# A change to a kernel

A Trainium2 kernel in raw Bass. Each change is traced through the code before it is run; then its result is given, and at the end why.

## The inputs

From the reference program:

~~~python
D_MODEL = 1024
BATCH = 1
SEQ = 512
DEPTH = 2
DEC_BATCH = 8
DEC_SEQ = 16
PAST_LEN = 256
CHUNK = 64
N_A_LAYERS = DEPTH // 2
N_B_LAYERS = DEPTH - N_A_LAYERS
MLSTM_INNER = 2 * D_MODEL
MLSTM_HEADS = 4
MLSTM_HEAD_DIM = MLSTM_INNER // MLSTM_HEADS
QKV_BLOCK = 4
CONV_WIDTH = 4
MLA_HEADS = 8
QK_NOPE_DIM = 128
QK_ROPE_DIM = 64
V_HEAD_DIM = 128
KV_LORA_RANK = 256
Q_LORA_RANK = 384
MLA_GATE_WIDTH = MLA_HEADS * V_HEAD_DIM
MLA_SCALE = 1.0 / math.sqrt(QK_NOPE_DIM + QK_ROPE_DIM)
ROPE_BASE = 10000.0
Q_BLOCK = 128
EPS = 1e-6
kernel_name = "yoco_mlstm_mla_stream_step"
~~~

The reference program's inputs, by name, type and shape:

~~~text
x_prompt: float32 [1, 512, 1024]
x_sample: float32 [8, 16, 1024]
state_mlstm_C: float32 [1, 8, 4, 512, 512]
state_mlstm_n: float32 [1, 8, 4, 512]
state_mlstm_m: float32 [1, 8, 4]
state_mlstm_conv: float32 [1, 8, 3, 2048]
cache_mla_ckv: float32 [8, 256, 256]
cache_mla_kpe: float32 [8, 256, 64]
a_norm_w: float32 [1, 1024]
a_w_in: float32 [1, 1024, 4096]
a_conv_w: float32 [1, 4, 2048]
a_conv_b: float32 [1, 2048]
a_w_q: float32 [1, 512, 4, 4]
a_w_k: float32 [1, 512, 4, 4]
a_w_v: float32 [1, 512, 4, 4]
a_w_gates: float32 [1, 6144, 8]
a_b_gates: float32 [1, 8]
a_outnorm_w: float32 [1, 2048]
a_skip: float32 [1, 2048]
a_w_out: float32 [1, 2048, 1024]
kv_norm_w: float32 [1024]
kv_w_dkv: float32 [1024, 320]
kv_latent_norm_w: float32 [256]
kv_w_uk: float32 [256, 8, 128]
kv_w_uv: float32 [256, 8, 128]
b_norm_w: float32 [1, 1024]
b_w_in: float32 [1, 1024, 1408]
b_q_norm_w: float32 [1, 384]
b_w_uq: float32 [1, 384, 1536]
b_w_out: float32 [1, 1024, 1024]
final_norm_w: float32 [1024]
~~~

## The kernel

This version passes the check below. Parts that the changes do not touch are left out, as marked.

~~~python
import math
from contextlib import ExitStack
import concourse.bass as bass
from concourse import mybir
F32 = mybir.dt.float32
BF16 = mybir.dt.bfloat16
ACT = mybir.ActivationFunctionType
ALU = mybir.AluOpType
AX_X = mybir.AxisListType.X
P = 128
SEQ, STREAMS, STEP, PAST = 512, 8, 16, 256
T = SEQ + STREAMS * STEP
TT = T // P
NP = SEQ // P
HALF = T // 2
D = 1024
KD = D // P
INNER = 2 * D
NI = INNER // P
HEADS, HD = 4, 512
KH = HD // P
TAPS = 4
# ... lines 23 to 27 left out
LAT, ROPE, QLORA = 256, 64, 384
RT, QT = LAT // P, QLORA // P
AH = 8
PAIRS = AH // 2
# ... lines 32 to 34 left out
FAR = -1e30
SLOTS = 4
CS = 4
STEPS = 2 * KH
# ... lines 39 to 63 left out
    def value(self, ahead=0):
# ... lines 65 to 74 left out
    def up(self, sem, step=1):
        self.tally(sem, step).k += 1
        return step
    def skip(self, sem, n=1, step=1):
        self.tally(sem, step).k += n
    def all(self, sem, ahead=0, step=1):
        t = self.tally(sem, step)
        v = t.value(ahead)
        return v if t.j is not None or v > 0 else None
    def next(self, sem, step=1):
        v = self.all(sem, 1, step)
        self.skip(sem, 1, step)
        return v
# ... lines 88 to 101 left out
def program(nc, i, o):
    with ExitStack() as ctx:
# ... lines 104 to 110 left out
        work = [pb("work_a", 1024), pb("work_b", 1024)]
        bank = [pb(f"bank_{n}", 512) for n in range(4)]
# ... lines 113 to 117 left out
        def halves(buf):
            return buf[:, :].rearrange("p (a b) -> p a b", a=2)[:, :, 0:HALF]
        def two(ap):
            return ap.rearrange("p (a b) -> p a b", a=2)
        def sb(name, shape, dt=F32):
            return ctx.enter_context(nc.sbuf_tensor(name, shape, dt))
        ident = sb("ident", [P, P])
# ... lines 125 to 136 left out
        arena = sb("arena", [P, ARENA])
# ... lines 138 to 148 left out
        def take(*dims):
            return shaped(cut(math.prod(dims)), dims)
        def take16(*dims):
            return shaped(cut(math.prod(dims) // 2).bitcast(BF16), dims)
        class Buffers:
            def __init__(self, stage, fill, free, bfill, bfree):
                def raised(what, which):
                    return {n: sem(f"{stage}_{what}_{n}") for n in which}
                self.fill, self.free = raised("work_filled", fill), raised("work_emptied", free)
                self.bfill, self.bfree = raised("bank_filled", bfill), raised("bank_emptied", bfree)
        A = Buffers("A", (0, 1), (0, 1), (0, 2), (0, 2))
        G = Buffers("G", (0, 1), (), (0, 2, 3), (0,))
        C = Buffers("C", (0, 1), (0, 1), (), ())
        Dd = Buffers("D", (), (), (0,), ())
        Dd.fill, Dd.free = C.fill, C.free
        E = Buffers("E", (0, 1), (0, 1), range(4), range(4))
        F = Buffers("F", (0, 1), (0, 1), (), ())
        O = Buffers("O", (0, 1), (0, 1), (), ())
        H = Buffers("H", (0, 1), (), (2, 3), (2, 3))
        names = """const_in ones_ready squares root normed tap0 conv_done xcs_ready xc_kept tail_kept
# ... lines 169 to 186 stand in the diff
         pv_mm, norm_done, turn_mm, turn_out, pc_mm, pc_out, y_added) = (sem(n) for n in names)
        x_in = [sem(f"x_in{n}") for n in range(4)]
        w_in = [sem(f"weights_in{n}") for n in range(SLOTS)]
# ... lines 190 to 258 left out
        bmask = take(STREAMS + 2)
# ... lines 260 to 262 left out
        parity = take(2, P)
        later = take(2, P)
# ... lines 265 to 275 left out
        gate = take(KD, T)
        og = gate
        ckv = take(RT, T)
# ... lines 279 to 295 stand in the diff
        osT = take(RT, AH, STREAMS, STEP)
        q0 = top[0]
        csq = take(QT, T)
        top[0] = q0
        qs = take(3, STREAMS, AH, STEP)
# ... lines 301 to 305 left out
        pairw = take(17, P)
        uq = pairw[:, 0:9].rearrange("p (a b) c -> p a b c", a=3)
        uk = pairw[:, 9:13].rearrange("p (a b) c -> p a b c", a=2)
        ukt = pairw[:, 13:17].rearrange("p (a b) c -> p a b c", a=2)
# ... lines 310 to 318 stand in the diff
        out_sq = [take(SEQ) for _ in range(2)]
        sample_sq = take(KD, P)
        warm = take(1)
        area[0] = xb.rearrange("p a b -> p (a b)")
        top[0] = 0
        keys = [take(10, P) for _ in range(2)] + [keys_c]
# ... lines 325 to 348 left out
        def query_place(h):
            return PROJ * h + (KH if h else PROJ)
        def key_kept(h, j):
# ... lines 352 to 357 stand in the diff
            return xin[s][:, PROMPT_X:XPW].rearrange("p (b w) -> p b w", w=HIST + STEP)[:, :, tap:tap + n]
        @block.sync
        def _(sp):
# ... lines 361 to 367 left out
            sp.dma_start(vec[:], i["vec"]).then_inc(vec_in, c.up(vec_in, 16))
# ... lines 369 to 372 left out
            for dst, name in [(wv_c, "wv"), (wk_c[:], "wk"), (bdmask[:], "bdmask")]:
                sp.dma_start(dst, i[name]).then_inc(base_in, c.up(base_in, 16))
            for dst, name in [(hist, "hist"), (wq_c[:], "wq"), (gqkv, "gqkv"), (ident[:], "ident")]:
                sp.dma_start(dst, i[name]).then_inc(const_in, c.up(const_in, 16))
            first_weights(2)
            first_weights(3)
            for dst, name in ((rowc[0:HEADS], "rows"), (n_t, "n0"), (bmask, "bmask"), (parity, "parity"), (later, "later"), (wq_rep, "wq_rep")):
                sp.dma_start(dst, i[name]).then_inc(misc_in, c.up(misc_in, 16))
# ... lines 381 to 413 left out
            def stage_b(h):
                for n in range(STEPS):
# ... lines 416 to 428 left out
                    if n == 1:
                        if h:
                            sp.wait_ge(y_ready, 2 * h)
                        sp.dma_start(zh, chunks(z_dram, h, slice(0, T))).then_inc(hz_in, 16)
                    if n == 6:
# ... lines 434 to 437 left out
                        else:
                            sp.dma_start(x1, i["x"]).then_inc(x1_in, c.up(x1_in, 16))
# ... lines 440 to 442 left out
            for dst, src in ((o["s_n"], n_t), (o["p_n"], p_n), (o["m"], m_out[0:HEADS])):
                sp.dma_start(dst, src).then_inc(out_done, c.up(out_done, 16))
            for s in range(CS):
                sp.wait_ge(c_out[s], 16 * HEADS * STEPS // CS)
            for s in range(2):
# ... lines 448 to 454 stand in the diff
                    load_weight((m + 1) * SLOTS + 2 * NI + s, s, C.fill[s // 2] if s % 2 == 0 else None)
            c.rounds(KD // 2, stage_c)
            at = 2 * NI + 2 * KD + SLOTS
            load_weight(at + 0, 0, Dd.fill[0])
            load_weight(at + 1, 1, Dd.fill[1])
            load_weight(at + 2, 2, Dd.fill[0])
            sp.dma_start(pairw, i["pairw"][0]).then_inc(pair_in, c.up(pair_in, 16))
# ... lines 462 to 466 left out
            sp.wait_ge(kpe_ready, c.next(kpe_ready))
            sp.dma_start(o["kpe"], kpe[0:ROPE]).then_inc(out_done, c.up(out_done, 16))
            load_weight(at + 6, 2, Dd.fill[0])
            load_weight(at + 7, 3, Dd.fill[1])
            for p in range(PAIRS - 1):
                sp.wait_ge(pair_done, c.next(pair_done))
                sp.dma_start(pairw, i["pairw"][p + 1]).then_inc(pair_in, c.up(pair_in, 16))
# ... lines 474 to 499 left out
        def _(pe):
            c = Counts(pe)
            mm = nc.tensor.matmul
            def tokens(buf, lhs, rhs, first, last):
                for a in range(2):
                    done = mm(halves(buf)[:, a, :], lhs, rhs[:, a * HALF:(a + 1) * HALF], start=first, stop=last)
                return done
# ... lines 507 to 583 left out
            def project_keys(h):
                ahead = len(key_ring(h))
# ... lines 586 to 628 left out
            def scores(h, t):
                if t == 0:
                    pe.wait_ge(q_out, (KH + 1) * (h + 1))
                    pe.wait_ge(k_kept, KH * (h + 1))
                    if h:
                        pe.wait_ge(bc_out, h + 1)
                        pe.wait_ge(small_out, 2 * h)
                if h and t >= 2:
                    pe.wait_ge(score_out, TT * h + t - 1)
                q0 = t * P
                for q in range(KH):
                    last = mm(score_bank(h, t), k_t[:, q, q0:q0 + P], xc[:, h * KH + q, q0:q0 + WID[t]],
                              start=q == 0, stop=q == KH - 1)
                    if q == KH - 1:
                        last.then_inc(score_mm, 1)
                    if t == 0:
                        old_sum(h, q)
                    elif h and t >= 2 and t - 2 + q < NP:
                        key_sum(t - 2, t - 2 + q)
# ... lines 648 to 682 left out
            def step(h, n, turns):
# ... lines 684 to 688 left out
                for g in range(4):
                    rows = slice(32 * g, 32 * g + 32)
# ... lines 691 to 705 left out
                for g in range(4):
                    rows = slice(32 * g, 32 * g + 32)
                    mm(bank[g][:, :], kz[h % 2][rows, par, q, :], v_s[h % 2][rows], start=True, stop=True,
                       tile_position=(32 * g, 0)).then_inc(upd_mm, 1)
# ... lines 710 to 717 left out
            def turn(h, t, steps):
                pe.wait_ge(norm_done, TT * h + t + 1)
                pe.wait_ge(upd_done, 4 * steps - 3)
                if TT * h + t:
                    pe.wait_ge(turn_out, TT * h + t)
                for q in range(KH):
                    last = nc.tensor.transpose(bank[0][:, q * P:(q + 1) * P], hn[t % 2][:, q * P:(q + 1) * P], ident[:])
                last.then_inc(turn_mm, 1)
# ... lines 726 to 826 left out
            last.then_inc(Dd.fill[0], c.up(Dd.fill[0]))
            c.skip(Dd.free[0])
            pe.wait_ge(squares_summed, c.next(squares_summed))
# ... lines 830 to 832 left out
            last.then_inc(G.bfill[2], c.up(G.bfill[2]))
# ... lines 834 to 838 left out
            def mean_square(sq_tiles, n):
                for k in range(n):
                    pe.wait_ge(squares, c.next(squares))
                    for a in range(2):
                        last = mm(bank[a][:, 0:HALF], ones_f[:], sq_tiles[:, k, a * HALF:(a + 1) * HALF],
                                  start=k == 0, stop=k == n - 1)
                last.then_inc(G.bfill[3], c.up(G.bfill[3]))
            project(Dd, 1, weights(1), xk, KD)
            project(Dd, 0, weights(2), xk, KD)
            pe.wait_ge(normed, c.all(normed, ahead=KD))
# ... lines 849 to 857 stand in the diff
            mean_square(csq, QT)
            project(Dd, 1, weights(3), xb, KD)
            pe.wait_ge(root, c.next(root))
            pe.wait_ge(lat_ready, c.next(lat_ready))
            for r in range(RT):
                last = nc.tensor.transpose(bank[0][:, r * P:(r + 1) * P], ckv[:, r, SEQ:T], ident[:])
            last.then_inc(Dd.bfill[0], c.up(Dd.bfill[0]))
            pe.wait_ge(kpe_ready, c.next(kpe_ready))
            pe.wait_ge(cq_ready, c.next(cq_ready))
            pe.wait_ge(Dd.free[0], c.all(Dd.free[0]))
            pe.wait_ge(Dd.free[1], c.all(Dd.free[1]))
# ... lines 869 to 874 stand in the diff
                for r in range(RT):
                    mm(bank[s][:, 0:PAST], qb[s][:, r, :], own[:, 2 * r:2 * r + 2, :], start=r == 0, stop=False)
                mm(bank[s][:, 0:PAST], qb[s][:, 2, :], own[:, 4:6, :], start=False, stop=True)
                for r in range(RT):
                    mm(bank[s][:, PAST:PAST + P], qb[s][:, r, :], ckv[:, r, SEQ:T], start=r == 0, stop=False)
                mm(bank[s][:, PAST:PAST + P], qb[s][:, 2, :], kpe[:, SEQ:T], start=False, stop=False)
                mm(bank[s][:, PAST:PAST + P], ones16[0:1, :], own_keys[0:1, b, :],
                                    start=False, stop=True).then_inc(E.bfill[s], c.up(E.bfill[s]))
# ... lines 883 to 888 left out
            def out_calls(n):
                for _ in range(n):
                    t, k = next(out_order)
                    w = t % 2
                    if k == 0:
                        if t < SLOTS:
                            slot = (2 + t) % SLOTS
                            pe.wait_ge(w_in[slot], c.next(w_in[slot], step=16))
                        else:
                            pe.wait_ge(out_w_in, 16 * (KD - SLOTS))
                        if (due := c.all(O.free[w])) is not None:
                            pe.wait_ge(O.free[w], due)
# ... lines 901 to 908 stand in the diff
                        last.then_inc(O.fill[w], c.up(O.fill[w]))
                        c.skip(O.free[w])
            def stage_e(p):
                pe.wait_ge(pair_in, c.next(pair_in, step=16))
                project(E, 0, lambda k: uq[:, 0, k, :], cq, QT)
                if p:
                    pe.wait_ge(gate_out, c.all(gate_out))
                project(E, 1, lambda k: uq[:, 1, k, :], cq, QT)
                project(E, 0, lambda k: uq[:, 2, k, :], cq, QT)
                for a in range(2):
                    w = 1 - a
                    pe.wait_ge(E.free[w], c.all(E.free[w]))
                    for r in range(RT):
                        last = mm(work[w][:, 0:SEQ], uk[:, a, r, :], ckv[:, r, 0:SEQ], start=r == 0, stop=r == RT - 1)
# ... lines 923 to 929 stand in the diff
                    for r in range(RT):
                        last = mm(work[0][:, t * 2 * P:(t + 1) * 2 * P], ckv[:, r, t * P:(t + 1) * P],
# ... lines 932 to 975 stand in the diff
                def gate_tiles(k_all):
                    for at in k_all:
                        r, k = divmod(at, KD)
                        slot = (2 * p + r) % SLOTS
                        if k == 0:
                            pe.wait_ge(w_in[slot], c.next(w_in[slot], step=16))
                            if r == 0:
                                pe.wait_ge(E.free[1], c.all(E.free[1]))
                            else:
                                pe.wait_ge(gate_out, c.all(gate_out))
                        last = tokens(work[1], ring[:, slot, k, :], xb[:, k, :], k == 0, k == KD - 1)
# ... lines 987 to 1011 stand in the diff
                s = b % 2
                pe.wait_ge(prob_ready, c.next(prob_ready))
                pe.wait_ge(E.bfree[2 + s], c.all(E.bfree[2 + s]))
                for q in range(3):
                    last = nc.tensor.transpose(bank[2 + s][:, q * P:(q + 1) * P], pexp_f[s][:, q * P:(q + 1) * P], ident[:])
                last.then_inc(E.bfill[2 + s], c.up(E.bfill[2 + s]))
                c.skip(E.bfree[2 + s])
            def sample_outputs(b):
                s = b % 2
                pe.wait_ge(E.bfree[2 + s], c.all(E.bfree[2 + s]))
                if (due := c.all(F.free[s])) is not None:
                    pe.wait_ge(F.free[s], due)
# ... lines 1024 to 1073 left out
        def _(act):
# ... lines 1075 to 1165 left out
            def weights(h):
# ... lines 1167 to 1171 left out
                for t in range(NP - 1):
                    a_s = cols[:, 0, t, h:h + 1]
                    raised = exp_ready if t == NP - 2 else act_own
# ... lines 1175 to 1193 left out
            def turned(h, t):
                act.wait_ge(turn_mm, TT * h + t + 1)
                if h and t in (0, NP):
                    act.wait_ge(y_ready, 2 * h - 1 if t == 0 else 2 * h)
                for q in range(KH):
                    raised = turn_out if q == KH - 1 else act_own
                    on = V_ON + h * KH + q
                    op = nc.scalar.activation(h_t[:, q, t * P:(t + 1) * P], bank[0][:, q * P:(q + 1) * P], ACT.Copy,
                                              scale=vec[:, on:on + 1])
                    op.then_inc(raised, c.up(raised))
# ... lines 1204 to 1260 left out
            def first_gate(r):
                act.wait_ge(Dd.fill[r], c.next(Dd.fill[r]))
                op = nc.scalar.activation(two(gate[:, r, :]), halves(work[r]), ACT.Silu)
                op.then_inc(Dd.free[r], c.up(Dd.free[r]))
# ... lines 1265 to 1276 left out
            act.wait_ge(Dd.bfill[0], c.next(Dd.bfill[0]))
            nc.scalar.activation(kv_tok, bank[0][:, 0:LAT], ACT.Copy).then_inc(tok_ready, c.up(tok_ready))
            def exponentials(bufs, b, out, n):
                act.wait_ge(max_ready, c.next(max_ready))
                op = nc.scalar.activation(out, bank[b][:, 0:n], ACT.Exp, bias=nmx[:, b:b + 1], scale=ASCALE,
# ... lines 1282 to 1288 stand in the diff
                    act.wait_ge(gate_out, c.all(gate_out))
                    for a in range(2):
                        tile = gate[:, 2 * p + a, :]
                        nc.scalar.activation(tile, tile, ACT.Silu).then_inc(gate_ready, c.up(gate_ready))
                def keep_gate(r):
                    if p == PAIRS - 1:
                        return
                    act.wait_ge(gate_mm, c.next(gate_mm))
                    op = nc.scalar.activation(two(gate[:, 2 * p + 2 + r, :]), halves(work[1]), ACT.Copy)
                    op.then_inc(gate_out, c.up(gate_out))
                act.wait_ge(E.fill[0], c.next(E.fill[0]))
# ... lines 1300 to 1326 stand in the diff
                s = b % 2
                if (due := c.all(F.fill[s])) is not None:
                    act.wait_ge(F.fill[s], due)
                act.wait_ge(E.bfill[2 + s], c.next(E.bfill[2 + s]))
                op = nc.scalar.activation(pts[s].rearrange("p a b -> p (a b)"), bank[2 + s][:, 0:3 * P], ACT.Copy)
                op.then_inc(E.bfree[2 + s], c.up(E.bfree[2 + s]))
                c.skip(F.fill[s])
            def square_out(t):
# ... lines 1335 to 1337 left out
                dst = out_sq[t % 2] if t else out_sum
                nc.scalar.activation(dst, x1[:, t, 0:SEQ], ACT.Square).then_inc(out_squared, c.up(out_squared))
# ... lines 1340 to 1366 left out
        def _(dve):
# ... lines 1368 to 1380 left out
            def add_square(k):
                dve.wait_ge(squares, c.next(squares))
                raised = squares_summed if k == KD - 1 else dve_own
# ... lines 1384 to 1415 left out
            def stage_a(j):
                for s in range(2):
# ... lines 1418 to 1433 left out
                    for tap in range(1, TAPS):
# ... lines 1435 to 1438 left out
                        raised = conv_done if tap == TAPS - 1 else dve_own
# ... lines 1440 to 1449 left out
                    for q, (slot, ready, out) in enumerate(((vs, vs_ready, v_out), (ks, ks_ready, k_out))):
# ... lines 1451 to 1456 left out
                        for m, (t, b) in enumerate(parts):
                            raised = ready if m else dve_own
# ... lines 1459 to 1464 left out
                        for m, (t, b) in enumerate(parts):
                            raised = A.bfree[2 * q] if m else dve_own
# ... lines 1467 to 1563 left out
            def stream_queries(h):
                dve.wait_ge(q_out, (KH + 1) * (h + 1))
                dve.wait_ge(dve_own, c.all(dve_own))
                for par in range(2):
                    raised = qm_ready if par else dve_own
# ... lines 1569 to 1571 left out
            def weight_args(h):
                if h:
                    dve.wait_ge(pv_mm, TT * h - 1)
                for t in range(TT):
                    raised = dmax_ready if t == TT - 1 else dve_own
# ... lines 1577 to 1633 left out
            def add_skip(h, part, tile):
                dve.wait_ge(turn_out, TT * h + tile + 1)
                for q in range(KH):
                    n = h * KH + q
                    raised = y_added if q == KH - 1 else dve_own
# ... lines 1639 to 1680 left out
            dve.wait_ge(x1_in, c.next(x1_in, step=16))
            for s in range(CS):
                dve.wait_ge(c_out[s], 16 * HEADS * STEPS // CS)
            def stage_c(m):
                for s in range(2):
# ... lines 1686 to 1688 left out
                    v.tensor_tensor(x, x, halves(work[s]), ALU.add).then_inc(C.free[s], c.up(C.free[s]))
# ... lines 1690 to 1694 left out
            for n, dst in enumerate((ckv[:, 0, :], ckv[:, 1, :], pe_raw)):
                w = n % 2
                dve.wait_ge(Dd.fill[w], c.next(Dd.fill[w]))
                op = v.tensor_tensor(two(dst), halves(work[w]), two(rstd[:]), ALU.mult)
                op.then_inc(Dd.free[w], c.up(Dd.free[w]))
                for k in range(4 * n, min(4 * n + 4, KD)):
                    scale_norm(xb, x1, V_BN, rstd[:], k, normed)
# ... lines 1702 to 1729 stand in the diff
                op.then_inc(max_ready, c.up(max_ready))
            def probabilities(bufs, b, rows):
                dve.wait_ge(bufs.bfree[b], c.next(bufs.bfree[b]))
# ... lines 1733 to 1762 stand in the diff
                    raised = (pair_done, dve_own, dve_own, E.free[1])[n]
                    op = v.tensor_copy(qs[:, r, :, p * 2 + a, :], own_tiles(work[1][:, n * P:(n + 1) * P]))
                    op.then_inc(raised, c.up(raised))
                def outputs(a):
                    if p == 0:
                        dve.wait_ge(Dd.free[a], KD // 2 + 4)
                    else:
                        dve.wait_ge(gate_ready, c.next(gate_ready))
                    dve.wait_ge(E.fill[0], c.next(E.fill[0]))
# ... lines 1772 to 1788 stand in the diff
            def add_out(t):
                w = t % 2
                dve.wait_ge(O.fill[w], c.next(O.fill[w]))
                x = x1[:, t, 0:SEQ]
                op = v.tensor_tensor(x, x, work[1][:, w * SEQ:(w + 1) * SEQ], ALU.add)
# ... lines 1794 to 1810 left out
            for g in range(2):
                dve.wait_ge(E.bfill[g], c.next(E.bfill[g]))
# ... lines 1813 to 1841 left out
        def _(pool):
# ... lines 1843 to 1849 left out
            for n in range(NI):
                for q, w in enumerate((wv_c, wk_s[:, 0:NI])):
                    op = g.tensor_tensor(basis[:, q, n, 0:P].rearrange("p (a b) -> p a b", b=4), bdmask[:],
                                         w[:, n].unsqueeze(1).to_broadcast([P, 32, 4]), ALU.mult)
                    raised = basis_ready if q else pool_own
# ... lines 1855 to 1877 left out
            def head_basis(h):
                if h:
                    pool.wait_ge(proj_mm, PROJ * h)
                for n, (out, w) in enumerate(((bdk, wk_s), (bdq, wq_c))):
                    for q in range(KH):
                        raised = bd_ready if n == 1 and q == KH - 1 else pool_own
# ... lines 1884 to 1895 left out
            def add_k(h, t):
                if t == 1:
                    pool.wait_ge(kw_ready, 6 * (h + 1))
                    first = kh[:, :, 0, :]
                else:
                    pool.wait_ge(pool_own, c.all(pool_own))
                    first = kwsum
                raised = kwsum_ready if t == NP - 1 else pool_own
# ... lines 1904 to 1929 left out
            c.skip(squares_summed)
            for k in range(1, KD):
                pool.wait_ge(squares, c.next(squares))
                raised = squares_summed if k == KD - 1 else pool_own
# ... lines 1934 to 1945 stand in the diff
                op = g.tensor_tensor(out_sum, out_sum, out_sq[t % 2], ALU.add)
                op.then_inc(out_summed, c.up(out_summed))
                pool.wait_ge(out_summed, c.all(out_summed))
def _tiles(a, k):
    return a.reshape(k, P, -1).transpose(1, 0, 2)
def _lay_out(np, x):
    f = np.float32
    at = lambda name: np.asarray(x[name])
    tokens = np.concatenate([at("x_prompt").reshape(SEQ, D), at("x_sample").reshape(STREAMS * STEP, D)])
# ... lines 1955 to 1980 left out
    rows = np.concatenate([bg.T, np.zeros((HEADS, 1), f), at("state_mlstm_m")[0].T, keep, reset,
                           np.eye(HEADS, dtype=f)], axis=1)
    token = np.arange(P)
    stream_of = token // STEP
    after = token[:, None] > token[None, :]
    other = stream_of[:, None] != stream_of[None, :]
    later = np.stack([after, after | other], axis=1).astype(f) * f(-FAR)
    parity = np.broadcast_to((stream_of % 2)[None, None, :] == np.arange(2)[None, :, None], (P, 2, P)).astype(f)
    bmask = np.concatenate([stream_of[:, None] == np.arange(STREAMS)[None, :],
                            (stream_of % 2)[:, None] == np.arange(2)[None, :]], axis=1).astype(f)
    c0 = at("state_mlstm_C")[0].transpose(1, 0, 3, 2).reshape(HEADS, 4, 2, KH, P, HD)
    c0 = c0.transpose(0, 2, 3, 4, 1, 5).reshape(HEADS * STEPS, P, 4, HD)
    n0 = at("state_mlstm_n")[0].reshape(STREAMS, HEADS, KH, P).transpose(3, 1, 2, 0)
    half = ROPE // 2
    pos = np.concatenate([np.arange(SEQ), PAST + np.tile(np.arange(STEP), STREAMS)]).astype(f)
    inv = f(10000.0) ** (-np.arange(half, dtype=f) / f(half))
# ... lines 1997 to 2011 stand in the diff
    kpe_t = np.concatenate([kpe_c, kpe_c], axis=2).transpose(0, 2, 1).reshape(STREAMS, P, 2, P)
# ... lines 2013 to 2023 stand in the diff
_OUT = {"y": (P, KD, T), "ckv": (P, RT, T), "kpe": (ROPE, T), "conv": (P, NI, 1 + STREAMS, HIST),
        "s_c": (HEADS * STEPS, P, 4, HD), "p_c": (HEADS * KH, P, HD), "s_n": (P, HEADS, KH, STREAMS),
        "p_n": (P, HEADS, KH), "m": (HEADS, 1 + STREAMS)}
def kernel(**inputs):
    import numpy as np
# ... lines 2029 to 2037 left out
    y, ckv, kpe, conv, s_c, p_c, s_n, p_n, m = (np.asarray(r[f"out_{n}"]) for n in
# ... lines 2039 to 2041 left out
    kpe = kpe.T
# ... lines 2043 to 2053 left out
~~~

## The check

Each version is built for the chip and then run in the instruction-level simulator with its race detector on. The run must end, and the outputs must be finite and agree with the reference within bounds. A version can fail by a data race, a semaphore race, a deadlock, NaN or inf, wrong values, a read of memory that it has not written, or a refusal by the build. The simulator fills memory that was never written with NaN and refuses most reads of bytes that still belong to an earlier tile.

## Change 1, to the kernel above

~~~diff
--- before.py
+++ after.py
@@ -169,18 +169,18 @@
             vs_ready ks_ready zs_ready stage_left softplus exp_args exp_rows sel_ready cols_ready misc_in
             hk_in hv_in hz_in bd_ready qm_ready kw_ready kwsum_ready
             dmax_ready var_ready pow_ready y_ready out_done pair_in lat_ready kpe_ready
-            qz_ready pair_done max_ready
+            qpe_ready pair_done max_ready
             prob_ready qb_ready tok_ready y_out dve_own act_own pool_own
-            x1_in basis_ready rope_mm vec_in base_in squares_summed gates_ready cq_ready masks_ready gate_mm gate_out gate_ready
+            x1_in basis_ready rope_swapped vec_in base_in squares_summed gates_ready cq_ready masks_ready gate_mm gate_out gate_ready
             out_squared out_summed prompt_root sample_squared sample_root y_sample
             bc_mm bc_out proj_mm q_out k_kept exp_ready score_mm score_out small_mm small_out upd_mm upd_done pv_mm norm_done turn_mm turn_out pc_mm pc_out y_added""".split()
         (const_in, ones_ready, squares, root, normed, tap0, conv_done, xcs_ready, xc_kept, tail_kept,
          vs_ready, ks_ready, zs_ready, stage_left, softplus, exp_args, exp_rows, sel_ready, cols_ready, misc_in,
          hk_in, hv_in, hz_in, bd_ready, qm_ready, kw_ready, kwsum_ready,
          dmax_ready, var_ready, pow_ready, y_ready, out_done, pair_in, lat_ready, kpe_ready,
-         qz_ready, pair_done, max_ready,
+         qpe_ready, pair_done, max_ready,
          prob_ready, qb_ready, tok_ready, y_out, dve_own, act_own, pool_own,
-         x1_in, basis_ready, rope_mm, vec_in, base_in, squares_summed, gates_ready,
+         x1_in, basis_ready, rope_swapped, vec_in, base_in, squares_summed, gates_ready,
          cq_ready, masks_ready, gate_mm, gate_out, gate_ready,
          out_squared, out_summed, prompt_root, sample_squared, sample_root, y_sample,
          bc_mm, bc_out, proj_mm, q_out, k_kept, exp_ready, score_mm, score_out, small_mm, small_out, upd_mm, upd_done,
@@ -279,17 +279,16 @@
         kpe = take(T)
         cq = take(QT, T)
         rope_c, rope_s = take(T), take(T)
-        swap = take(P)
         uv = take(RT, AH * P)
         pe_raw = take(T)
         rot = take(T)
         lsq = take(QT, T)
         kv_tok = take(LAT)
         lrstd, qrstd = take(T), take(T)
-        mask_l, mask_r = take16(P), take16(P)
         ones16 = take16(P)
         own_keys = take16(STREAMS, P)
-        mask_rows = take(2 * P + STREAMS * P)
+        mask_rows = take(STREAMS * P)
+        pexp = [take(SEQ) for _ in range(2)]
         k0 = top[0]
         xk = take(KD, T)
         top[0] = k0
@@ -310,9 +309,8 @@
         qn = [take(T) for _ in range(2)]
         kn = [take(SEQ) for _ in range(2)]
         vp = take(NP, 2 * P)
-        ptm = take(NP, SEQ)
-        qz = take(2, T)
-        pexp = [take(SEQ) for _ in range(2)]
+        ptm = [take(NP, SEQ) for _ in range(2)]
+        qpe = take(T)
         top[0] = 0
         out_w = take(KD - SLOTS, KD, P)
         out_sum = take(SEQ)
@@ -352,6 +350,8 @@
             before = sum(vector_keeps(h, n) == vector_keeps(h, j) for n in range(j + 1))
             return KH * h + before if vector_keeps(h, j) else (KH + 1) * h + before + (1 if h else 0)
         out_after = {0: (0, 1), 1: (2,), 3: (3,), 4: (4,), 5: (5,)}
+        def swapped(n):
+            return slice(32 * (n ^ 1), 32 * (n ^ 1) + 32)
         def own_tiles(ap):
             return ap.rearrange("p (b t) -> p b t", t=STEP)
         def x_streams(s, tap, n=STEP):
@@ -448,7 +448,7 @@
                 sp.wait_ge(cp_out[s], 16 * HEADS * KH // 2)
             sp.wait_ge(out_done, c.all(out_done, step=16))
             sp.wait_ge(y_ready, 2 * HEADS)
-            for dst, name in ((rope_c, "cos"), (rope_s, "sin"), (swap, "swap"), (uv, "uv"), (mask_rows[0:1], "masks")):
+            for dst, name in ((rope_c, "cos"), (rope_s, "sin"), (uv, "uv"), (mask_rows[0:1], "masks")):
                 sp.dma_start(dst, i[name]).then_inc(misc_in, c.up(misc_in, 16))
             def stage_c(m):
                 for s in range(SLOTS):
@@ -849,9 +849,6 @@
             project(Dd, 1, weights(3), xb, KD)
             mean_square(lsq, RT)
             project(Dd, 0, weights(0), xb, KD)
-            for a in range(2):
-                last = mm(bank[2 + a][:, 0:HALF], swap, pe_raw[:, a * HALF:(a + 1) * HALF], start=True, stop=True)
-            last.then_inc(rope_mm, c.up(rope_mm))
             project(Dd, 1, weights(1), xb, KD)
             project(Dd, 0, weights(2), xb, KD)
             pe.wait_ge(root, c.next(root))
@@ -869,6 +866,8 @@
             def sample_scores(b):
                 s = b % 2
                 own = keys[b % 3]
+                if b == 0:
+                    pe.wait_ge(masks_ready, c.next(masks_ready))
                 pe.wait_ge(keys_in[b % 3], c.next(keys_in[b % 3], step=16))
                 pe.wait_ge(qb_ready, c.next(qb_ready))
                 pe.wait_ge(E.bfree[s], c.all(E.bfree[s]))
@@ -901,8 +900,8 @@
                         else:
                             pe.wait_ge(E.free[1], c.all(E.free[1]))
                             pe.wait_ge(gate_out, c.all(gate_out))
-                    if t == 0 and k == KD - 1:
-                        pe.wait_ge(E.free[0], c.all(E.free[0]))
+                    if t == 0 and k >= KD - 2:
+                        pe.wait_ge(E.free[0], c.all(E.free[0], ahead=k - KD + 1))
                     last = mm(work[1][:, w * SEQ:(w + 1) * SEQ], out_weight(t, k), og[:, k, 0:SEQ],
                               start=k == 0, stop=k == KD - 1)
                     if k == KD - 1:
@@ -923,7 +922,11 @@
                     last.then_inc(E.fill[w], c.up(E.fill[w]))
                     c.skip(E.free[w])
                 pe.wait_ge(E.free[1], c.all(E.free[1]))
-                tokens(work[1], swap, pe_raw, True, True).then_inc(E.fill[1], c.up(E.fill[1]))
+                for a in range(2):
+                    for r in range(RT):
+                        at = (2 * a + r) * P
+                        last = mm(work[1][:, at:at + P], ukt[:, a, r, :], qn[a][:, SEQ:T], start=True, stop=True)
+                last.then_inc(E.fill[1], c.up(E.fill[1]))
                 c.skip(E.free[1])
                 pe.wait_ge(E.free[0], c.all(E.free[0]))
                 for t in range(NP):
@@ -932,44 +935,38 @@
                                   uv[:, r, bass.ts(p, 2 * P)], start=r == 0, stop=r == RT - 1)
                 last.then_inc(E.fill[0], c.up(E.fill[0]))
                 c.skip(E.free[0])
-                pe.wait_ge(E.free[1], c.all(E.free[1]))
-                for a in range(2):
-                    for r in range(RT):
-                        at = (2 * a + r) * P
-                        last = mm(work[1][:, at:at + P], ukt[:, a, r, :], qn[a][:, SEQ:T], start=True, stop=True)
-                last.then_inc(E.fill[1], c.up(E.fill[1]))
-                c.skip(E.free[1])
-                def scores(u):
-                    a, t = divmod(u, NP)
+                def scores(t):
                     n = (t + 1) * P
-                    b = u % 2
-                    if u == 0:
-                        pe.wait_ge(qz_ready, c.next(qz_ready))
+                    if t == 0:
+                        pe.wait_ge(qpe_ready, c.next(qpe_ready))
                         if p == 0:
                             pe.wait_ge(tok_ready, c.next(tok_ready))
-                            pe.wait_ge(masks_ready, c.next(masks_ready))
-                    if (due := c.all(E.bfree[b])) is not None:
-                        pe.wait_ge(E.bfree[b], due)
-                    mm(bank[b][:, 0:n], qn[a][:, t * P:(t + 1) * P], kn[a][:, 0:n], start=True, stop=False)
-                    mm(bank[b][:, n - P:n], mask_l[0:1, :], mask_r[0:1, :], start=False, stop=False)
-                    op = mm(bank[b][:, 0:n], qz[:, a, t * P:(t + 1) * P], kpe[:, 0:n], start=False, stop=True)
-                    op.then_inc(E.bfill[b], c.up(E.bfill[b]))
-                    c.skip(E.bfree[b])
-                def turn(u):
-                    t, b = u % NP, 2 + u % 2
-                    pe.wait_ge(prob_ready, c.next(prob_ready))
-                    if (due := c.all(E.bfree[b])) is not None:
-                        pe.wait_ge(E.bfree[b], due)
-                    for s in range(t + 1):
-                        last = nc.tensor.transpose(bank[b][:, s * P:(s + 1) * P], pexp[u % 2][:, s * P:(s + 1) * P], ident[:])
-                    last.then_inc(E.bfill[b], c.up(E.bfill[b]))
-                    c.skip(E.bfree[b])
+                    for a in range(2):
+                        if (due := c.all(E.bfree[a])) is not None:
+                            pe.wait_ge(E.bfree[a], due)
+                        mm(bank[a][:, 0:n], qn[a][:, t * P:(t + 1) * P], kn[a][:, 0:n], start=True, stop=False)
+                    for a in range(2):
+                        rows = slice(a * ROPE, (a + 1) * ROPE)
+                        op = mm(bank[a][:, 0:n], qpe[rows, t * P:(t + 1) * P], kpe[rows, 0:n], start=False, stop=True,
+                                tile_position=(a * ROPE, 0))
+                        op.then_inc(E.bfill[a], c.up(E.bfill[a]))
+                        c.skip(E.bfree[a])
+                def turn(t):
+                    for a in range(2):
+                        b = 2 + a
+                        pe.wait_ge(prob_ready, c.next(prob_ready))
+                        if (due := c.all(E.bfree[b])) is not None:
+                            pe.wait_ge(E.bfree[b], due)
+                        for s in range(t + 1):
+                            last = nc.tensor.transpose(bank[b][:, s * P:(s + 1) * P], pexp[a][:, s * P:(s + 1) * P], ident[:])
+                        last.then_inc(E.bfill[b], c.up(E.bfill[b]))
+                        c.skip(E.bfree[b])
                 def outputs(a):
-                    pe.wait_ge(E.bfree[2], c.all(E.bfree[2]))
-                    pe.wait_ge(E.bfree[3], c.all(E.bfree[3]))
-                    pe.wait_ge(E.free[0], c.all(E.free[0]))
+                    pe.wait_ge(E.bfree[2 + a], c.all(E.bfree[2 + a]))
+                    if a == 0:
+                        pe.wait_ge(E.free[0], c.all(E.free[0]))
                     for s in range(NP):
-                        last = mm(work[0][:, a * SEQ + s * P:a * SEQ + SEQ], vp[:, s, a * P:(a + 1) * P], ptm[:, s, s * P:SEQ],
+                        last = mm(work[0][:, a * SEQ + s * P:a * SEQ + SEQ], vp[:, s, a * P:(a + 1) * P], ptm[a][:, s, s * P:SEQ],
                                   start=s == 0, stop=True, skip_group_check=True)
                     last.then_inc(E.fill[0], c.up(E.fill[0]))
                     c.skip(E.free[0])
@@ -987,25 +984,30 @@
                         if k == KD - 1:
                             last.then_inc(gate_mm, c.up(gate_mm))
                             c.skip(gate_out)
-                def filler(n, part):
+                gates = iter(range(2 * KD))
+                def filler(n_gate, n_out):
                     if p < PAIRS - 1:
-                        gate_tiles([2 * n + part])
+                        gate_tiles([next(gates) for _ in range(n_gate)])
                     else:
-                        out_calls({0: (1, 1), 1: (1, 0)}[part][n % 2])
+                        out_calls(n_out)
                 scores(0)
-                for u in range(1, 2 * NP):
-                    scores(u)
-                    filler(u - 1, 0)
-                    filler(u - 1, 1)
-                    if u == NP + 1:
-                        outputs(0)
-                    turn(u - 1)
-                turn(2 * NP - 1)
+                filler(4, 3)
+                scores(1)
+                turn(0)
+                filler(4, 3)
+                scores(2)
+                turn(1)
+                filler(2, 2)
+                scores(3)
+                turn(2)
+                filler(4, 4)
+                turn(3)
                 if p == PAIRS - 1:
                     sample_scores(0)
-                filler(2 * NP - 1, 0)
+                filler(1, 0)
+                outputs(0)
                 outputs(1)
-                filler(2 * NP - 1, 1)
+                filler(1, 0)
             for p in range(PAIRS):
                 stage_e(p)
             def sample_turn(b):
@@ -1282,7 +1284,7 @@
                                           accum_out=rsum[:, b:b + 1])
                 op.then_inc(bufs.bfree[b], c.up(bufs.bfree[b]))
             def stage_e(p):
-                for w, dst in ((0, qn[0]), (1, qn[1]), (0, pe_raw)):
+                for w, dst in ((0, pe_raw), (1, qn[0]), (0, qn[1])):
                     act.wait_ge(E.fill[w], c.next(E.fill[w]))
                     nc.scalar.activation(two(dst), halves(work[w]), ACT.Copy).then_inc(E.free[w], c.up(E.free[w]))
                 if p:
@@ -1300,27 +1302,29 @@
                 act.wait_ge(E.fill[0], c.next(E.fill[0]))
                 op = nc.scalar.activation(vp.rearrange("p a b -> p (a b)"), work[0][:, :], ACT.Copy)
                 op.then_inc(E.free[0], c.up(E.free[0]))
-                def turned(u):
-                    t, b = u % NP, 2 + u % 2
-                    act.wait_ge(E.bfill[b], c.next(E.bfill[b]))
-                    op = nc.scalar.activation(ptm[:, 0:t + 1, t * P:(t + 1) * P],
-                                              bank[b][:, 0:(t + 1) * P].rearrange("p (a b) -> p a b", b=P), ACT.Copy)
-                    op.then_inc(E.bfree[b], c.up(E.bfree[b]))
-                for u in range(2 * NP):
-                    exponentials(E, u % 2, pexp[u % 2][:, 0:(u % NP + 1) * P], (u % NP + 1) * P)
-                    if u:
-                        turned(u - 1)
-                    if u == NP:
+                def turned(t):
+                    for a in range(2):
+                        b = 2 + a
+                        act.wait_ge(E.bfill[b], c.next(E.bfill[b]))
+                        op = nc.scalar.activation(ptm[a][:, 0:t + 1, t * P:(t + 1) * P],
+                                                  bank[b][:, 0:(t + 1) * P].rearrange("p (a b) -> p a b", b=P), ACT.Copy)
+                        op.then_inc(E.bfree[b], c.up(E.bfree[b]))
+                for t in range(NP):
+                    if t:
+                        turned(t - 1)
+                    if t == 2:
                         keep_gate(0)
-                    if p == PAIRS - 1 and u in (NP, NP + 1):
-                        sample_queries(u - NP)
-                turned(2 * NP - 1)
+                    for a in range(2):
+                        exponentials(E, a, pexp[a][:, 0:(t + 1) * P], (t + 1) * P)
+                    if p == PAIRS - 1 and t >= 2:
+                        sample_queries(t - 2)
+                turned(NP - 1)
                 keep_gate(1)
                 c.skip(E.fill[0], 2)
-                c.skip(E.fill[1], 3)
+                c.skip(E.fill[1], 2)
             def sample_queries(b):
                 if b == 0:
-                    act.wait_ge(E.free[1], 4 * PAIRS)
+                    act.wait_ge(E.free[1], 3 * PAIRS)
                 op = nc.scalar.activation(qb[b % 2], qs[:, :, b].rearrange("p a h t -> p a (h t)"), ACT.Copy)
                 op.then_inc(qb_ready, c.up(qb_ready))
             def sample_turned(b):
@@ -1702,28 +1706,23 @@
             invert(lrstd)
             for k in range(RT):
                 scale_norm(ckv, ckv, V_LN, lrstd, k, lat_ready if k == RT - 1 else dve_own)
-            dve.wait_ge(misc_in, 16 * 11)
-            def rotate(outs, done, free):
-                v.tensor_tensor(two(rot), halves(work[1]), two(rope_s), ALU.mult).then_inc(dve_own, c.up(dve_own))
-                v.tensor_tensor(pe_raw, pe_raw, rope_c, ALU.mult).then_inc(free, c.up(free))
+            dve.wait_ge(misc_in, 16 * 10)
+            def rotate(out, done):
+                v.tensor_tensor(out, pe_raw, rope_c, ALU.mult).then_inc(dve_own, c.up(dve_own))
+                dve.wait_ge(rope_swapped, c.next(rope_swapped))
+                v.tensor_tensor(rot, rot, rope_s, ALU.mult).then_inc(dve_own, c.up(dve_own))
                 dve.wait_ge(dve_own, c.all(dve_own))
-                dve.wait_ge(free, c.all(free))
-                for m, (rows, out) in enumerate(outs):
-                    raised = done if m == len(outs) - 1 else dve_own
-                    v.tensor_tensor(out[rows], pe_raw[rows], rot[rows], ALU.add).then_inc(raised, c.up(raised))
-            dve.wait_ge(rope_mm, c.next(rope_mm))
-            for a in range(2):
-                part = slice(a * HALF, (a + 1) * HALF)
-                op = v.tensor_tensor(rot[:, part], bank[2 + a][:, 0:HALF], rope_s[:, part], ALU.mult)
-                op.then_inc(dve_own, c.up(dve_own))
-            v.tensor_tensor(pe_raw, pe_raw, rope_c, ALU.mult).then_inc(dve_own, c.up(dve_own))
-            dve.wait_ge(dve_own, c.all(dve_own))
-            v.tensor_tensor(kpe, pe_raw, rot, ALU.add).then_inc(kpe_ready, c.up(kpe_ready))
+                v.tensor_tensor(out, out, rot, ALU.add).then_inc(done, c.up(done))
+            rotate(kpe, kpe_ready)
             invert(qrstd)
             for k in range(QT):
                 scale_norm(cq, cq, V_QN, qrstd, k, cq_ready if k == QT - 1 else dve_own)
-            def row_max(bufs, b, n):
+            def row_max(bufs, b, n, hide=False):
                 dve.wait_ge(bufs.bfill[b], c.next(bufs.bfill[b]))
+                if hide:
+                    unseen = bank[b][0:ROPE, n - ROPE:n]
+                    v.tensor_scalar(unseen, unseen, FAR, None, ALU.add).then_inc(dve_own, c.up(dve_own))
+                    dve.wait_ge(dve_own, c.all(dve_own))
                 v.reduce_max(mx[:, b:b + 1], bank[b][:, 0:n], AX_X).then_inc(dve_own, c.up(dve_own))
                 dve.wait_ge(dve_own, c.all(dve_own))
                 op = v.tensor_scalar(nmx[:, b:b + 1], mx[:, b:b + 1], -ASCALE, None, ALU.mult)
@@ -1733,30 +1732,22 @@
                 v.reciprocal(rinv[:, b:b + 1], rsum[:, b:b + 1]).then_inc(dve_own, c.up(dve_own))
                 dve.wait_ge(dve_own, c.all(dve_own))
                 v.tensor_scalar(rows, rows, rinv[:, b:b + 1], None, ALU.mult).then_inc(prob_ready, c.up(prob_ready))
-            v.memset(qz, 0.0).then_inc(dve_own, c.up(dve_own))
-            dve.wait_ge(dve_own, c.all(dve_own))
             def stage_e(p):
+                c.skip(E.fill[0])
+                dve.wait_ge(E.free[0], 6 * p + 1)
+                rotate(qpe, qpe_ready)
+                dve.wait_ge(qpe_ready, c.all(qpe_ready))
+                if p == 0:
+                    dve.wait_ge(masks_ready, c.next(masks_ready))
+                for a, rows in enumerate((slice(0, ROPE), slice(ROPE, P))):
+                    op = v.tensor_copy(qs[rows, 2, :, p * 2 + a, :], own_tiles(qpe[rows, SEQ:T]))
+                    op.then_inc(dve_own, c.up(dve_own))
+                c.skip(E.fill[0])
                 c.skip(E.fill[1])
-                c.skip(E.free[1])
                 for a in range(2):
                     w = 1 - a
-                    if a:
-                        c.skip(E.fill[0], 2)
                     dve.wait_ge(E.fill[w], c.next(E.fill[w]))
                     v.tensor_copy(kn[a], work[w][:, 0:SEQ]).then_inc(E.free[w], c.up(E.free[w]))
-                dve.wait_ge(E.fill[1], c.next(E.fill[1]))
-                v.tensor_tensor(pe_raw, pe_raw, rope_c, ALU.mult).then_inc(dve_own, c.up(dve_own))
-                v.tensor_tensor(two(rot), halves(work[1]), two(rope_s), ALU.mult).then_inc(E.free[1], c.up(E.free[1]))
-                dve.wait_ge(dve_own, c.all(dve_own))
-                dve.wait_ge(E.free[1], c.all(E.free[1]))
-                for a, rows in enumerate((slice(0, ROPE), slice(ROPE, P))):
-                    raised = qz_ready if a else dve_own
-                    v.tensor_tensor(qz[rows, a, :], pe_raw[rows], rot[rows], ALU.add).then_inc(raised, c.up(raised))
-                dve.wait_ge(qz_ready, c.all(qz_ready))
-                dve.wait_ge(dve_own, c.all(dve_own))
-                for a in range(2):
-                    op = v.tensor_copy(qs[:, 2, :, p * 2 + a, :], own_tiles(qz[:, a, SEQ:T]))
-                    op.then_inc(dve_own, c.up(dve_own))
                 dve.wait_ge(E.fill[1], c.next(E.fill[1]))
                 for n in range(4):
                     a, r = divmod(n, RT)
@@ -1772,17 +1763,16 @@
                     h = p * 2 + a
                     op = v.tensor_tensor(og[:, h, 0:SEQ], work[0][:, a * SEQ:(a + 1) * SEQ], gate[:, h, 0:SEQ], ALU.mult)
                     op.then_inc(E.free[0], c.up(E.free[0]))
-                for u in range(2 * NP):
-                    row_max(E, u % 2, (u % NP + 1) * P)
-                    if u == 0:
-                        c.skip(E.fill[0])
-                    else:
-                        probabilities(E, (u - 1) % 2, pexp[(u - 1) % 2][:, 0:((u - 1) % NP + 1) * P])
-                    if u == NP + 1:
-                        outputs(0)
-                probabilities(E, 1, pexp[1])
+                c.skip(E.fill[0])
+                for t in range(NP):
+                    n = (t + 1) * P
+                    for a in range(2):
+                        row_max(E, a, n, hide=True)
+                    for a in range(2):
+                        probabilities(E, a, pexp[a][:, 0:n])
                 if p == PAIRS - 1:
                     row_max(E, 0, 3 * P)
+                outputs(0)
                 outputs(1)
             for p in range(PAIRS):
                 stage_e(p)
@@ -1934,12 +1924,24 @@
                 g.tensor_tensor(gate[:, 0, :], gate[:, 0, :], gate[:, k, :], ALU.add).then_inc(raised, c.up(raised))
                 if k < KD - 1:
                     pool.wait_ge(pool_own, c.all(pool_own))
-            pool.wait_ge(misc_in, 16 * 11)
-            for dst, first in ((mask_l, 0), (mask_r, P)):
-                g.tensor_copy(dst[0:1], mask_rows[0:1, first:first + P]).then_inc(pool_own, c.up(pool_own))
-            op = g.tensor_copy(own_keys[0:1].rearrange("p a b -> p (a b)"), mask_rows[0:1, 2 * P:])
+            pool.wait_ge(misc_in, 16 * 10)
+            op = g.tensor_copy(own_keys[0:1].rearrange("p a b -> p (a b)"), mask_rows[0:1])
             op.then_inc(pool_own, c.up(pool_own))
-            g.memset(ones16[0:1], 1.0).then_inc(masks_ready, c.up(masks_ready))
+            g.memset(ones16[0:1], 1.0).then_inc(pool_own, c.up(pool_own))
+            def swap_halves():
+                for n in range(4):
+                    raised = rope_swapped if n == 3 else pool_own
+                    if n:
+                        pool.wait_ge(pool_own, c.all(pool_own))
+                    g.tensor_copy(rot[swapped(n)], pe_raw[32 * n:32 * n + 32]).then_inc(raised, c.up(raised))
+            pool.wait_ge(Dd.free[0], KD // 2 + 2)
+            swap_halves()
+            pool.wait_ge(kpe_ready, c.next(kpe_ready))
+            g.memset(qs[:, 2], 0.0).then_inc(masks_ready, c.up(masks_ready))
+            pool.wait_ge(masks_ready, c.all(masks_ready))
+            for p in range(PAIRS):
+                pool.wait_ge(E.free[0], 6 * p + 1)
+                swap_halves()
             pool.wait_ge(out_squared, c.next(out_squared))
             for t in range(1, KD):
                 pool.wait_ge(out_squared, c.next(out_squared))
@@ -1997,15 +1999,13 @@
     ang = (pos[None, :] * inv[:, None]).astype(f)
     cos = np.tile(np.cos(ang), (4, 1)).astype(f)
     sin = np.tile(np.concatenate([-np.sin(ang), np.sin(ang)]), (2, 1)).astype(f)
-    swap = np.zeros((P, P), f)
-    swap[(token // ROPE) * ROPE + (token + half) % ROPE, token] = 1.0
     uq = at("b_w_uq")[0].reshape(QT, P, PAIRS, 2, P + ROPE)
     nope = uq[..., :P].transpose(2, 1, 3, 0, 4)
     rope = uq[..., P:].transpose(2, 1, 0, 3, 4).reshape(PAIRS, P, 1, QT, P)
     uk = at("kv_w_uk")
     uk_a = uk.reshape(RT, P, PAIRS, 2, P).transpose(2, 1, 3, 0, 4)
     uk_t = uk.transpose(2, 1, 0).reshape(P, PAIRS, 2, RT, P).transpose(1, 0, 2, 3, 4)
-    pairw = np.concatenate([np.concatenate([nope, rope], axis=2).reshape(PAIRS, P, 9, P),
+    pairw = np.concatenate([np.concatenate([rope, nope], axis=2).reshape(PAIRS, P, 9, P),
                             uk_a.reshape(PAIRS, P, 4, P), uk_t.reshape(PAIRS, P, 4, P)], axis=2)
     ckv_c, kpe_c = at("cache_mla_ckv"), at("cache_mla_kpe")
     keys_t = ckv_c.transpose(0, 2, 1).reshape(STREAMS, RT, P, 2, P).transpose(0, 2, 1, 3, 4).reshape(STREAMS, P, 4, P)
@@ -2013,11 +2013,11 @@
     by_token = ckv_c.reshape(STREAMS, 2, P, RT, P).transpose(0, 2, 1, 3, 4).reshape(STREAMS, P, 4, P)
     keys = np.concatenate([keys_t, kpe_t, by_token], axis=2)
     own_keys = np.where(stream_of[None, :] == np.arange(STREAMS)[:, None], 0.0, FAR)
-    masks = np.concatenate([token < 64, np.where(token < 64, 0.0, FAR), own_keys.reshape(-1)]).astype(f)[None]
+    masks = own_keys.reshape(1, -1).astype(f)
     return {
         "x": _tiles(tokens.T, KD), "stream": stream, "vec": vec, "wq": padded(compact("a_w_q")), "wq_rep": wq_rep,
         "wk": padded(compact("a_w_k")), "wv": compact("a_w_v"), "gqkv": gqkv, "hist": hist, "rows": rows,
-        "later": later, "parity": parity, "bmask": bmask, "c0": c0, "n0": n0, "cos": cos, "sin": sin, "swap": swap,
+        "later": later, "parity": parity, "bmask": bmask, "c0": c0, "n0": n0, "cos": cos, "sin": sin,
         "uv": _tiles(at("kv_w_uv").reshape(LAT, AH * P), RT), "pairw": pairw, "keys": keys, "masks": masks, "ident": np.eye(P, dtype=f),
         "bdmask": (np.arange(32)[None, :, None] == (token // 4)[:, None, None]).astype(f) * np.ones((1, 1, 4), f),
     }
~~~

### Trace

1. The hunks in order.
- Names: `qz_ready` becomes `qpe_ready` and `rope_mm` becomes `rope_swapped`, at the same positions in both lists.
- Layout: `swap`, `mask_l`, `mask_r` go, `mask_rows` shrinks to 1024 words, `pexp` moves ahead of `k0`; `ptm` doubles, and `qpe` replaces `qz`.
- `swapped(n)` helper; sync loads four tensors, not five.
- PE: the rope matmuls go; `masks_ready` moves to `sample_scores`; `out_calls` waits at k=6 too; stage E is reordered with both heads per t, and rope scores use row tiles at 0 and 64.
- ACT: order `pe_raw, qn[0], qn[1]`; t loop; `E.free[1]` target 3*PAIRS.
- DVE: `rotate`, in-place `hide`, new stage E.
- Pool: `swap_halves`, memset of `qs[:, 2]`.
- Host: no swap matrix, rope first in `pairw`, masks only `own_keys`.

2. DMA count. Six loads go to `misc_in` early (rows, n0, bmask, parity, later, wq_rep); cos, sin, uv, masks make ten. Both `misc_in, 16 * 10` waits match. The masks are 8*128 = 1024 values into `mask_rows[0:1]`, 1024 wide.

3. Space. Before `k0`: -128 -128 -256 +1024 = +512 words. From `pairw` on: 2176+1280+1024+1024+4096+640 = 10240 words against 9856 before. The areas' sizes are in left-out lines, so no total can be formed; 10240 equals NI*T, which would suit an area of that shape, but that is not shown.

4. The k-rope rotation. Pool waits `Dd.free[0], KD // 2 + 2` = 6. Stage C gives 4, ckv[0] gives 5, pe_raw gives 6, so pe_raw is written. Four copies map 0→32, 32→0, 64→96, 96→64, the same permutation as the removed matrix; the last raises `rope_swapped` after waiting for the other three. DVE writes kpe, waits `rope_swapped` 1, scales `rot`, waits `dve_own`, adds.
Does DVE's first read of pe_raw have its own order after its write, now that `rope_mm` is gone? The rotation follows `invert(lrstd)` and the scaling of ckv. Their inner waits are left out. The Trainium skill's Vector page warns that same-engine read-after-write needs a semaphore; a wait on `dve_own` inside `invert(lrstd)`, after its own op, would cover the earlier write of pe_raw. No failure follows from the printed lines.

5. Pool's memset of `qs[:, 2]`. Offsets from `k0`: osT 0–2048, csq 2048–3968, qs 2048–5120, so `qs[:, 2]` is 4096–5120. It misses csq but lies on xk (0–5120). Is xk still being read? Its last readers are the projections for ckv[1] and pe_raw, and `Dd.free[0]` ≥ 6 follows the last one through fill and DVE. That orders the memset.
DVE waits `masks_ready` before its half copies into qs. `ones16` and `own_keys` are covered as well: `swap_halves` waits `pool_own` after them, before `masks_ready`, which PE takes at b==0.

6. Stage E counts for one pair. fill[0]: pe_raw, qn[1], kn[1], vp, two outputs = 6. fill[1]: qn[0], kn[0], ukt product = 3.
- ACT takes fill[0] 1 and 2, has two successive waits (3, 4) before vp, then skips 2: 6. fill[1]: 1, skip 2: 3.
- DVE: fill[0] skip, skip, next 3, skip 4, next 5 and 6; fill[1] skip, 2, 3.
- E.free[0] rises 6 per pair and E.free[1] 3, so `6 * p + 1` is exactly pe_raw and `3 * PAIRS` = 12 the last qs copy.

7. Reuse of pe_raw, rot and qpe. For p=1, pe_raw's project waits E.free[0] = 6, meaning DVE has run outputs(1) of p=0, after its rotate and hence after `rope_swapped`. So ACT's overwrite of pe_raw, Pool's of rot and DVE's of qpe follow every old reader; PE's score reads of qpe precede the project in PE order. For p=0, PE waited `kpe_ready` before stage E, and Pool did too.

8. ukt product moved earlier. It reads qn[0] and qn[1]: kn's `E.free[w]` waits, w=1 then w=0, cover both ACT copies. The removed `E.free[1]` wait is matched by the one ahead of the block, covering kn[0]. `pair_done` comes after this last pairw read.

9. Scores. t=0: both nope matmuls open bank[0] and bank[1], then K=64 tiles at rows 0 and 64 add. Could row tiles collide in one bank? Tile 0 writes bank 0 and tile 64 bank 1, so the two K=64 tiles share no bank. The old zero-padded product used the same kpe rows, so the sums agree.
kn is ready through the E.free waits. First bank use is covered by tok_ready, cq_ready and root.

10. Masking. The old product added FAR where query row < 64 and key column in the last 64 of n. `bank[b][0:ROPE, n - ROPE:n]` is that block. DVE writes fp32 to PSUM, waits, reduces; ACT waits `max_ready`. FAR = -1e30 stays finite.

11. Softmax loop. t=1: ACT does turned(0), waiting bfill 2 and 3, before rewriting pexp; PE has then read it. DVE order is max 0, max 1, prob 0, prob 1; nmx[b] and rsum[b] are rewritten only after the previous probabilities and bfree.
Deadlock? scores(1) needs exp(0), turn(0) needs prob(0), and ACT t=1 needs turn(0), which follows scores(1). No cycle. At t=3 the same holds, then turned(3) frees banks 2 and 3 for outputs.

12. Gates: 4+4+2+4+1+1 = 16. Tile 8 waits `gate_out` in `filler(2, 2)`, after turn(1); keep_gate(0) needs turned(1) and the eighth tile, both earlier on PE. keep_gate(1) waits for the final tile, and PE's next `gate_out` wait is in the next pair.

13. Last pair. Fillers make 3+3+2+4 = 12 calls, as before (8 fillers of 1, four more of 1). The order `out_order` is left out. k=6 now waits all-1 of E.free[0], k=7 all: heads 6 and 7. outputs(1) no longer waits for outputs(0), but writes columns 512–1023, the other bank of work[0]. sample_scores(0) precedes outputs on PE, as row_max(E,0) does on DVE; qb comes from ACT at t=2, after E.free[1] = 12. No cycle.

14. ptm[a] rewritten in p=1: turned(0) waits a PE transpose issued after the old outputs. Host order `[rope, nope]` agrees with `uq[:, 0]` into pe_raw.

15. Weighing: no printed line yields a fault. The riskiest new access is Pool's memset over xk's bytes, closed by `pool.wait_ge(Dd.free[0], KD // 2 + 2)`; Pool's rot overwrite is closed by E.free[0] ≥ 6p+1. What remains is unseen: area sizes and sync waits. The forecast is a pass.

Verdict before the run: it passes the check (chance of passing: 83 in 100).

### Result

The version passed the check.

## Why change 1 passed

A near version failed with a data race:

~~~text
RaceCondition: Single-core race (core 0)
READ(arena) without proper synchronization with prior op WRITE(arena) which is DVE instruction #996, but this READ is only synchronized with DVE instructions through #993.
Prior Instruction I-5499 : DVE TensorTensor wait:S[E_work_filled_0]>=23 out=[dt.float32@arena_set+14080:[[36976, 128], [1, 512]]] in=[dt.float32@work_a_set:[[1024, 128], [1, 512]], dt.float32@arena_set+14080:[[36976, 128], [1, 512]]] op=AluOpType.mult  update:S[E_work_emptied_0]++1
[cut]
~~~

From that version to this one:

~~~diff
--- before.py
+++ after.py
@@ -901,6 +901,6 @@
                             pe.wait_ge(E.free[1], c.all(E.free[1]))
                             pe.wait_ge(gate_out, c.all(gate_out))
-                    if t == 0 and k == KD - 1:
-                        pe.wait_ge(E.free[0], c.all(E.free[0]))
+                    if t == 0 and k >= KD - 2:
+                        pe.wait_ge(E.free[0], c.all(E.free[0], ahead=k - KD + 1))
                     last = mm(work[1][:, w * SEQ:(w + 1) * SEQ], out_weight(t, k), og[:, k, 0:SEQ],
                               start=k == 0, stop=k == KD - 1)
~~~

The change made `outputs(1)` on PE wait for `E.free[0]` only `if a == 0`. In the kernel before, the second call also waited until DVE had finished `outputs(0)`, which in the last pair writes head 6 of `og`. That protected a later read of `og[:, 6, 0:SEQ]`.

In the near version nothing replaced it: `out_calls` waited only at `k == KD - 1`. The message names the write, a DVE multiply waiting for `E_work_filled_0` >= 23 and raising `E_work_emptied_0`. With six fills per pair, 6*3+5 = 23 is `outputs(0)` of the last pair, hence head 6. The reader is not named; likely it is the t=0, k=6 matmul. The read was ordered only through #993, likely the last `probabilities` multiply, with the two compute operations of `row_max(E, 0, 3 * P)` between it and #996.

The passing version waits at `k >= KD - 2` with `ahead=k - KD + 1`: 24-1 = 23 at k=6 and 24 at k=7, each before the read of its head. The last two increments come from DVE's two `outputs` in order, so 23 covers head 6.

The rule, shown by the message, is that the checker demands a wait that covers the producer's write before a cross-engine read. The Trainium skill's architecture page likewise says engines synchronize only through semaphores.

On a chip. No chip run of this version is shown, and a pass in the simulator leaves that open.

The trace in hindsight. The forecast was right. Step 13 decided it: "k=6 now waits all-1 of E.free[0], k=7 all: heads 6 and 7", beside the note that `outputs(1)` no longer waits for `outputs(0)`. It did not say that the lost wait is why k=6 needs its own, and step 15 ranked the Pool memset as the riskiest instead, with the `rot` overwrite named beside it.

The pass settles, in the simulator, the doubts of step 3 on area sizes, step 4 on the left-out inner waits and step 15 on the sync waits. Step 13 rested on the left-out `out_order`.

To carry over. When a producer-side wait is dropped so that two output halves can overlap, list every later read that relied on it, and check that each reader waits for the count that covers its own half.
